# A change to a kernel

A Trainium2 kernel in Tile for eight cores. Each change is traced through the code before it is run; then its result is given, and at the end why.

## The inputs

From the reference program:

~~~python
D_MODEL = 1024
BATCH = 1
SEQ = 512
DEPTH = 1
HEAD_DIM = 64
DSA_HEADS = 8
DSA_LATENT = 128
IDX_HEADS = 8
IDX_DIM = 32
DSA_TOPK_MAX = 256
NSA_HEADS = 8
NSA_KV_HEADS = 2
NSA_GROUP = NSA_HEADS // NSA_KV_HEADS
CMP_LEN = 32
CMP_STRIDE = 16
CMP_HIDDEN = 128
SLC_LEN = 64
SLC_TOPN = 16
WINDOW = 512
FORCE_BONUS = 1e6
Q_BLOCK = 128
D_FF = 4 * D_MODEL
RMS_EPS = 1e-6
NEG_INF = -1e30
WIDTH_A = DSA_HEADS * HEAD_DIM
WIDTH_B = NSA_HEADS * HEAD_DIM
NSA_KV_W = NSA_KV_HEADS * HEAD_DIM
COL_SIZES = (WIDTH_A, DSA_LATENT, IDX_HEADS * IDX_DIM, IDX_DIM, IDX_HEADS,
             WIDTH_B, 6 * NSA_KV_W, 3 * NSA_HEADS, 2 * D_MODEL)
D_IN = WIDTH_A + DSA_LATENT + IDX_HEADS * IDX_DIM + IDX_DIM + IDX_HEADS + WIDTH_B + 6 * NSA_KV_W + 3 * NSA_HEADS + 2 * D_MODEL
kernel_name = "hybrid_dsa_nsa_gated_block"
_drawn_inputs = setup_float32
def setup_float32(seed: int = 0) -> dict:
    key = jax.random.key(0)
    ks = jax.random.split(key, 24)
    f32 = jnp.float32
    L, dh = DEPTH, HEAD_DIM
    def nrm(k, shape, scale):
        return jax.random.normal(k, shape, f32) * scale
    def gain(k, n):
        return 1.0 + 0.05 * jax.random.normal(k, (DEPTH, n), f32)
    return {
        "x": nrm(ks[0], (BATCH, SEQ, D_MODEL), 1.0),
        "g_mix": gain(ks[1], D_MODEL),
        "w_in": nrm(ks[2], (L, D_MODEL, D_IN), D_MODEL ** -0.5),
        "g_q_a": gain(ks[3], dh),
        "g_k_a": gain(ks[4], dh),
        "g_lat_a": gain(ks[5], DSA_LATENT),
        "w_uk_a": nrm(ks[6], (L, DSA_LATENT, dh), DSA_LATENT ** -0.5),
        "w_uv_a": nrm(ks[7], (L, DSA_LATENT, dh), DSA_LATENT ** -0.5),
        "g_q_b": gain(ks[8], dh),
        "g_kc_b": gain(ks[9], dh),
        "g_ks_b": gain(ks[10], dh),
        "g_kw_b": gain(ks[11], dh),
        "pe_cmp_b": nrm(ks[12], (L, CMP_LEN, dh), 0.1),
        "phi_k1_b": nrm(ks[13], (L, CMP_LEN * dh, CMP_HIDDEN), (CMP_LEN * dh) ** -0.5),
        "phi_k2_b": nrm(ks[14], (L, CMP_HIDDEN, dh), CMP_HIDDEN ** -0.5),
        "phi_v1_b": nrm(ks[15], (L, CMP_LEN * dh, CMP_HIDDEN), (CMP_LEN * dh) ** -0.5),
        "phi_v2_b": nrm(ks[16], (L, CMP_HIDDEN, dh), CMP_HIDDEN ** -0.5),
        "w_up_a": nrm(ks[17], (L, WIDTH_A, D_MODEL), WIDTH_A ** -0.5),
        "w_up_b": nrm(ks[18], (L, WIDTH_B, D_MODEL), WIDTH_B ** -0.5),
        "w_out": nrm(ks[19], (L, D_MODEL, D_MODEL), D_MODEL ** -0.5),
        "g_mlp": gain(ks[20], D_MODEL),
        "w_ff1": nrm(ks[21], (L, D_MODEL, D_FF), D_MODEL ** -0.5),
        "w_ff2": nrm(ks[22], (L, D_FF, D_MODEL), D_FF ** -0.5),
    }
def setup_float32(seed=0):
    import zlib
    import numpy as np
    out = dict(_drawn_inputs(seed))
    spreads = {}
    factors = {'g_q_a': 5.941,
     'g_k_a': 7.701,
     'g_lat_a': 3.301,
     'g_q_b': 8.0,
     'g_kc_b': 23.464,
     'g_ks_b': 8.0,
     'g_kw_b': 8.0,
     'pe_cmp_b': 3.113}
    for name, (base, spread) in spreads.items():
        noise = np.random.default_rng([zlib.crc32(name.encode()), seed]).standard_normal(out[name].shape)
        drawn = base * np.exp(spread * noise) if base else spread * noise
        out[name] = __import__('jax').numpy.asarray(drawn.astype(out[name].dtype))
    for name, factor in factors.items():
        out[name] = (out[name] * factor).astype(out[name].dtype)
    return out
def setup_inputs():
    return {k: jnp.asarray(v).astype(jnp.bfloat16) for k, v in setup_float32(0).items()}
~~~

## The kernel

This version passes the check below. Parts that the changes do not touch are left out, as marked.

~~~python
import numpy as np
import ml_dtypes
from contextlib import ExitStack
from concourse import mybir
import concourse.bass as bass
BF = mybir.dt.bfloat16
F16 = mybir.dt.float16
F32 = mybir.dt.float32
ACT = mybir.ActivationFunctionType
ALU = mybir.AluOpType
AX = mybir.AxisListType
NEG = -1e30
EPS = 1e-6
G8 = [list(range(8))]
C8 = ("core_a", "core_b", "hbm")
SYNC = mybir.DependencyInfo(mybir.DependencyClass.Sync, mybir.DependencyReason.DATA)
def input_shard_spec():
    return {
        "w_ff1": (None, None, C8),
        "w_ff2": (None, C8, None),
    }
def _tables():
    bf = ml_dtypes.bfloat16
    p = np.arange(128)
    E = np.zeros((128, 2, 4, 8, 16))
    for half in range(2):
        for i in range(64):
            E[half * 64 + i, half, i // 16, :, i % 16] = 1
    blk64 = np.zeros((128, 128))
    blk64[:64, :64] = 1 / 64
    blk64[64:, 64:] = 1 / 64
    ones128 = np.full((128, 128), 1 / 128)
    hm = np.zeros((8, 16, 8, 3))
    for h in range(8):
        hm[h, :, h, :] = 1
    U = np.zeros((128, 2, 8, 16))
    for c in range(8):
        U[0:2, 0, c, :] = 2.0 ** -(2 * (c % 4) + c // 4 + 1)
        U[0:2, 1, c, :] = 2.0 ** -(c + 1)
    for i in range(16):
        U[2 + i, :, :, i] = 1
    cbf = np.concatenate([blk64, ones128, hm.reshape(128, 24), U.reshape(128, 256), E.reshape(128, 1024)], 1)
    S = np.zeros((128, 64))
    S[p, p % 64] = 1
    swap = np.zeros((128, 128))
    swap[p, (p + 64) % 128] = 1
    cf = np.concatenate([S, swap, np.eye(128), np.concatenate([S.T, 0 * S.T], 0)], 1)
    corebf = np.zeros((8, 128, 544))
    coref = np.zeros((8, 128, 260))
    srel = np.arange(-384, 128)
    for r in range(8):
        corebf[r, 0, :512] = (srel // 128) * 128
        corebf[r, 1, :512] = srel % 128
        for i in range(16):
            corebf[r, 2 + i, :512] = np.where(srel > 8 * i + r, NEG, 0)
        t = 8 * np.arange(64) + r
        c = np.arange(32)
        bad = (16 * c[None] + 31 > t[:, None]) | (c[None] == 31)
        corebf[r, :64, 512:544] = np.where(bad, NEG, 0)
        for half in range(2):
            s = 256 * half + np.arange(256)
            coref[r, half * 64:half * 64 + 64, :256] = np.where(s[None] > t[:, None], NEG, 0)
        tt = 8 * (16 * np.arange(4)[None, None] + np.arange(16)[None, :, None]) + r
        coref[r, :, 256:260] = np.broadcast_to(tt >= 31, (8, 16, 4)).reshape(128, 4)
    return np.eye(128).astype(bf), cbf.astype(bf), cf.astype(np.float32), corebf.astype(bf), coref.astype(np.float32)
def kernel(tc, ins, outs):
    nc = tc.nc
    V, A, T, SP, PL = nc.vector, nc.scalar, nc.tensor, nc.sync, nc.gpsimd
# ... lines 69 to 73 left out
    cbf_d = nc.inline_tensor(cbf_np, name="cbf_d")
# ... lines 75 to 77 left out
    vb_dram = nc.dram_tensor("vb_all", [64, 8, 256], F16)
    va_dram = nc.dram_tensor("va_all", [64, 8, 128], F16)
    with ExitStack() as es:
        P = es.enter_context(tc.sbuf_pool(name="sb", bufs=1))
        W2 = es.enter_context(tc.sbuf_pool(name="w2", bufs=3))
        psA = es.enter_context(tc.psum_pool(name="psA", bufs=2))
        psS = es.enter_context(tc.psum_pool(name="psS", bufs=3))
        psT = es.enter_context(tc.psum_pool(name="psT", bufs=2))
        psO = es.enter_context(tc.psum_pool(name="psO", bufs=1))
        def bank(pool, shape):
            n = int(np.prod(shape[1:]))
            t = pool.tile([128, 512], F32, tag="b", name="ps")
            ap = t[0:shape[0], 0:n]
            if len(shape) == 3:
                ap = ap.rearrange("p (a b) -> p a b", a=shape[1])
            elif len(shape) == 4:
                ap = ap.rearrange("p (a b c) -> p a b c", a=shape[1], b=shape[2])
            return ap
        es2 = ExitStack()
        pe_ = es2.enter_context(tc.sbuf_pool(name="early", bufs=1))
        early = {"xo", "junk", "widx", "wk4", "wkv", "wqb", "wqbp", "hT32", "dg", "kI", "acc"}
        WE = es2.enter_context(tc.sbuf_pool(name="we", bufs=2))
        def sb(name, shape, dt=BF, pool=None):
            return (pool or (pe_ if name in early else P)).tile(shape, dt, name=name)
        xo = sb("xo", [64, 1024])
        SP.dma_start(out=xo[:], in_=x.rearrange("(i r) d -> r i d", r=8)[bass.ds(pid, 1)].rearrange("o i d -> (o i) d"))
        ident_t = sb("ident", [128, 128])
        A.dma_start(out=ident_t[:], in_=id_d[:, :])
        gm = sb("gm", [16, 128])
        A.dma_start(out=gm[0:8, :], in_=ins["g_mix"].rearrange("o (k p) -> (o k) p", p=128))
        A.dma_start(out=gm[8:16, :], in_=ins["g_mlp"].rearrange("o (k p) -> (o k) p", p=128))
        cf = sb("cf", [128, 448], F32)
        wsrc = w_in.rearrange("(k p) c -> p k c", p=128)
        widx = sb("widx", [128, 8, 296])
        SP.dma_start(out=widx[:], in_=wsrc[:, :, 640:936])
        SP.dma_start(out=cf[:], in_=cf_d[:, :])
        gv = sb("gv", [16, 128])
        PL.memset(gv[:], 0.0)
        PL.dma_start(out=gv[0:1, :], in_=ins["g_lat_a"][0:1, :])
        for row, nm in ((1, "g_q_a"), (2, "g_k_a"), (3, "g_q_b"), (4, "g_ks_b"), (5, "g_kw_b"), (6, "g_kc_b")):
            PL.dma_start(out=gv[row:row + 1, :].rearrange("o (a b) -> o a b", a=2),
                         in_=ins[nm][0:1, :].unsqueeze(1).to_broadcast([1, 2, 64]))
        coref = sb("coref", [128, 260], F32)
        cbf = sb("cbf", [128, 1560])
        corebf = sb("corebf", [128, 544])
        bulk = []
        keep = {}
        def load(out, in_, after=None, small=False):
            d = SP.dma_start(out=out, in_=in_)
            if small:
                return
            n = 2 if "late" in keep else 3
            if len(bulk) >= n:
                tc.add_manual_dep(d.ins, bulk[-n].ins.name, SYNC, reason="throttle")
            if after is not None:
                tc.add_manual_dep(d.ins, after.ins.name, SYNC, reason="order")
            bulk.append(d)
        wkv = sb("wkv", [128, 8, 792])
        wc = sb("wc", [128, 8, 128])
        wqa = sb("wqa", [128, 8, 512])
        wukv = sb("wukv", [128, 2, 64])
        w1 = sb("w1", [128, 2, 4, 128])
        pe2 = sb("pe2", [4, 2, 64])
        wqb = sb("wqb", [128, 8, 512])
        w2 = sb("w2", [128, 2, 64])
        wgm = sb("wgm", [128, 8, 256])
        wup = sb("wup", [128, 2, 4, 1024])
        load(wkv[:, 0:2, 256:], wsrc[:, 0:2, 1704:2240])
        def loads2(after):
            for k in (2, 4, 6):
                load(wkv[:, k:k + 2, 256:], wsrc[:, k:k + 2, 1704:2240], after)
            SP.dma_start(out=coref[:], in_=coref_d[bass.ds(pid, 1), :, :].rearrange("o p c -> (o p) c"))
            load(cbf[:, 0:536], cbf_d[:, 0:536])
            for k in range(0, 8, 2):
                load(wqb[:, k:k + 2], wsrc[:, k:k + 2, 936:1448])
            load(corebf[:], corebf_d[bass.ds(pid, 1), :, :].rearrange("o p c -> (o p) c"), small=True)
            load(cbf[:, 536:1048], cbf_d[:, 536:1048], small=True)
            for k in range(0, 8, 4):
                load(wkv[:, k:k + 4, 0:256], wsrc[:, k:k + 4, 1448:1704])
            pesrc = ins["pe_cmp_b"][0].rearrange("(l r) d -> r l d", r=8)[bass.ds(pid, 1)].rearrange("o l d -> (o l) d")
            SP.dma_start(out=pe2[:], in_=pesrc.unsqueeze(1).to_broadcast([4, 2, 64]))
            for kv, nm in enumerate("kv"):
                src = ins["phi_%s1_b" % nm][0].rearrange("(l r d) h -> r d l h", l=4, r=8)[bass.ds(pid, 1)].rearrange("o d l h -> (o d) l h")
                for s in range(2):
                    load(w1[64 * s:64 * s + 64, kv], src, small=True)
            load(cbf[:, 1048:], cbf_d[:, 1048:])
            load(wc[:], wsrc[:, :, 512:640])
            SP.dma_start(out=wukv[:, 0], in_=ins["w_uk_a"][0])
            SP.dma_start(out=wukv[:, 1], in_=ins["w_uv_a"][0])
            SP.dma_start(out=w2[:, 0], in_=ins["phi_k2_b"][0])
            SP.dma_start(out=w2[:, 1], in_=ins["phi_v2_b"][0])
            load(wgm[:], wsrc[:, :, bass.ds(pid * 256 + 2240, 256)])
        def loads3():
            for k in range(0, 8, 2):
                load(wqa[:, k:k + 2], wsrc[:, k:k + 2, 0:512])
            srcb = ins["w_up_b"][0].rearrange("(s q d) c -> s d q c", s=2, q=4, d=64)
            for s in range(2):
                load(wup[64 * s:64 * s + 64, 1], srcb[s])
            srca = ins["w_up_a"][0].rearrange("(q p) c -> p q c", q=4)
            for q in range(0, 4, 2):
                load(wup[:, 0, q:q + 2], srca[:, q:q + 2])
        ident = ident_t[:]
        blk64 = cbf[:, 0:128]
        ones128 = cbf[:, 128:256]
        hm = cbf[:, 256:280]
        U = cbf[:, 280:536].rearrange("p (m c) -> p m c", m=2)
        Eg = cbf[:, 536:1048].rearrange("p (g c) -> p g c", g=4)
        Eh = cbf[:, 536:1560].rearrange("p (h g c) -> p h g c", h=2, g=4)
        Sf = cf[:, 0:64]
        swapf = cf[:, 64:192]
        identf = cf[:, 192:320]
        dupf = cf[0:64, 320:448]
        Tpos = corebf[:, 0:512]
        cmask = corebf[0:64, 512:543]
# ... lines 192 to 194 left out
        KT = sb("KT", [128, 8, 2, 64], F16)
        KTa = sb("KTa", [128, 8, 64], F16)
        zall = sb("zall", [128, 8, 124], F16)
        hall = sb("hall", [128, 8, 8, 64], F16)
        gall = sb("gall", [128, 8, 2, 64])
        xall = [sb("xall%d" % i, [128, 8, 8, 32]) for i in range(2)]
# ... lines 201 to 211 left out
        sems = iter(cc.sems)
        def gather(dst, src, pat, rearr=False):
            s = next(sems)
            kw = {"rearrange" if rearr else "repeat": pat}
            inc = cc.remote_dma_broadcast_einops(dst, src, remote_sem=s, **kw)
            cc.wait_inc(s, inc, acquire=[dst])
        A2A = "R p S f -> S p R f"
# ... lines 219 to 221 left out
        V.memset(epst[:], EPS)
        onet = sb("onet", [128, 1], F32)
        V.memset(onet[:], 1.0)
        onesf_t = sb("onesf", [128, 128], F32)
        V.memset(onesf_t[:], 1.0)
        onesf = onesf_t[:]
        BDi = sb("BDi", [128, 4, 2, 2, 64])
        PL.memset(BDi[:], 0.0)
        qbd = {}
        for nm in "ab":
            qbd[nm] = sb("bh" + nm, [128, 4, 2, 4, 16], F16)
            PL.memset(qbd[nm][:], 0.0)
        gps = bank(psT, [128, 16])
        T.matmul(gps, lhsT=gm[:], rhs=ident[0:16, 0:16], start=True, stop=True)
        xps = bank(psT, [128, 8, 64])
        for k in range(8):
            T.matmul(xps[:, k, :], lhsT=xo[:, 128 * k:128 * k + 128], rhs=ident[0:64, 0:64], start=True, stop=True)
        junk = sb("junk", [64, 1024])
        ss = sb("ss", [64, 1], F32)
        A.activation(out=junk[:], in_=xo[:], func=ACT.Square, accum_out=ss[:])
        gT = sb("gT", [128, 16], F32)
        V.tensor_copy(gT[:], gps)
        hT32 = sb("hT32", [128, 8, 64], F32)
        V.tensor_tensor(out=hT32[:], in0=xps, in1=gT[:, 0:8].unsqueeze(2).to_broadcast([128, 8, 64]), op=ALU.mult)
        rr = sb("rr", [64, 1], F32)
        A.activation(out=rr[:], in_=ss[:], func=ACT.Ln, scale=1.0 / 1024, bias=epst[0:64, :])
        A.activation(out=rr[:], in_=rr[:], func=ACT.Exp, scale=-0.5)
        hhi = sb("hhi", [128, 8, 64])
        A.copy(hhi[:], hT32[:])
        dg = sb("dg", [64, 64], F32)
        V.tensor_scalar(out=dg[:], in0=ident[0:64, 0:64], scalar1=rr[:], scalar2=None, op0=ALU.mult)
# ... lines 253 to 255 left out
        T.matmul(rps, lhsT=onesf[0:64, :], rhs=dg[:], start=True, stop=True)
        R = sb("R", [128, 64], F32)
        hlo = sb("hlo", [128, 8, 64])
        V.tensor_tensor(out=hlo[:], in0=hT32[:], in1=hhi[:], op=ALU.subtract)
        V.tensor_copy(R[:], rps)
        xT = sb("xT", [128, 8, 64])
        A.copy(xT[:], xps)
        def proj(out, lhs, hs=None):
            hs = hs or (hhi, hlo)
            n = 8 * len(hs)
            i = 0
            for h in hs:
                for k in range(8):
                    T.matmul(out, lhsT=lhs(k), rhs=h[:, k, :], start=(i == 0), stop=(i == n - 1))
                    i += 1
        def proj_tok(out, rhs, hs):
            n = 8 * len(hs)
            i = 0
            for h in hs:
                for k in range(8):
                    T.matmul(out, lhsT=h[:, k, :], rhs=rhs(k), start=(i == 0), stop=(i == n - 1))
                    i += 1
        def rstd(out, ps):
            A.activation(out=out, in_=ps, func=ACT.Ln, bias=epst[:])
            A.activation(out=out, in_=out, func=ACT.Exp, scale=-0.5)
        def sigm(out, e, in_, scale):
            A.activation(out=e, in_=in_, func=ACT.Exp, scale=-scale)
            PL.tensor_scalar(out=e, in0=e, scalar1=1e18, scalar2=None, op0=ALU.min)
            A.activation(out=e, in_=e, func=ACT.Ln, bias=onet[0:e.shape[0], :])
            A.activation(out=out, in_=e, func=ACT.Exp, scale=-1.0)
# ... lines 286 to 290 left out
        V.tensor_tensor(out=kI[:], in0=kps, in1=R[:], op=ALU.mult)
        kI2 = sb("kI2", [128, 2, 64])
        V.tensor_copy(kI2[:, 0], kI[:])
        kdone = V.tensor_tensor(out=kI2[:, 1], in0=kI[:], in1=kI2[:, 0], op=ALU.subtract)
        gather(kIall[:], kI2[:], "R p a f -> S p R a f")
        loads2(kdone)
        def warm(n, rhs):
            wb = bank(psT, [128, 512])
            for _ in range(n):
                T.matmul(wb, lhsT=ident, rhs=rhs, start=True, stop=True)
        for q in range(2):
            qps = bank(psS, [128, 64])
            proj(qps, lambda k: widx[:, k, 128 * q:128 * q + 128])
            for h4 in range(4):
                sl = slice(32 * h4, 32 * h4 + 32)
                A.copy(BDi[sl, 2 * q + h4 // 2, 0, h4 % 2, :], qps[sl])
            for h4 in range(4):
                sl = slice(32 * h4, 32 * h4 + 32)
                V.tensor_tensor(out=BDi[sl, 2 * q + h4 // 2, 1, h4 % 2, :], in0=qps[sl], in1=BDi[sl, 2 * q + h4 // 2, 0, h4 % 2, :], op=ALU.subtract)
        w8 = bank(psS, [8, 64])
        proj(w8, lambda k: widx[:, k, 288:296])
        w8s = sb("w8s", [8, 2, 64], F32)
        A.copy(w8s[:], w8.unsqueeze(1).to_broadcast([8, 2, 64]))
        hr = sb("hr", [128, 8, 64], F16)
        PL.tensor_tensor(out=hr[:], in0=hT32[:], in1=R[:].unsqueeze(1).to_broadcast([128, 8, 64]), op=ALU.mult)
        acc = sb("acc", [128, 512], F32)
        for pr in range(4):
# ... lines 318 to 321 left out
            if pr == 0:
                wps = bank(psT, [128, 4, 2])
                T.matmul(wps.rearrange("p a b -> p (a b)"), lhsT=w8s[:].rearrange("p a b -> p (a b)"), rhs=identf[0:8, 0:8], start=True, stop=True)
                wp = sb("wp", [128, 4], F32)
                V.tensor_copy(wp[0:64, :], wps[0:64, :, 0])
                V.tensor_copy(wp[64:128, :], wps[64:128, :, 1])
                gvp = bank(psT, [128, 16])
                T.matmul(gvp, lhsT=gv[:], rhs=ident[0:16, 0:16], start=True, stop=True)
            rl = WE.tile([128, 512], F32, tag="rl", name="rl")
            A.activation(out=rl[:], in_=lps, func=ACT.Relu)
            if pr == 0:
                V.tensor_scalar(out=acc[:], in0=rl[:], scalar1=wp[:, 0:1], scalar2=None, op0=ALU.mult)
            else:
                V.scalar_tensor_tensor(out=acc[:], in0=rl[:], scalar=wp[:, pr:pr + 1], in1=acc[:], op0=ALU.mult, op1=ALU.add)
        gvT = sb("gvT", [128, 16], F32)
        A.copy(gvT[:], gvp)
        kg = sb("kg", [128, 4], F32)
        for j, (a, b) in enumerate(((2, 1), (4, 3), (5, 3), (6, 3))):
            PL.tensor_scalar(out=kg[:, j:j + 1], in0=gvT[:, a:a + 1], scalar1=gvT[:, b:b + 1], scalar2=0.125,
                             op0=ALU.mult, op1=ALU.mult)
        KTo = sb("KTo", [128, 2, 64], F16)
        KTao = sb("KTao", [128, 64], F16)
        Co = sb("Co", [128, 2, 64], F16)
        Vo = sb("Vo", [64, 384], F16)
        sqk = sb("sqk", [128, 3, 64])
        rk = sb("rk", [128, 3, 64], F32)
        HR = (hr,)
        wqbp = sb("wqbp", [128, 8, 4, 2, 64])
        wq2 = wqb[:].rearrange("p k (s q d) -> p s k q d", s=2, q=4)
        def perm(k):
            for h in range(2):
                (PL if h and k < 6 else V).tensor_copy(wqbp[:, k:k + 2, :, h, :], wq2[:, h, k:k + 2])
        perm(0)
        swp = bank(psA, [128, 2, 64])
        proj(swp[:, 0, :], lambda k: wkv[:, k, 256:384], HR)
        proj(swp[:, 1, :], lambda k: wkv[:, k, 512:640], HR)
        A.activation(out=sqk[:, 1:3], in_=swp, func=ACT.Square)
        sps = bank(psS, [128, 256])
        for half in range(2):
            T.matmul(sps[64 * half:64 * half + 64, :], lhsT=Sf, rhs=acc[:, 256 * half:256 * half + 256], start=True, stop=True)
        sc = sb("sc", [128, 256], F32)
        V.tensor_tensor(out=sc[:], in0=sps, in1=caus0, op=ALU.add)
# ... lines 364 to 371 left out
        def tk(n):
            for _ in range(n):
                if tkq:
                    tkq.pop(0)()
        def merge(sc):
            tps = bank(psT, [128, 128])
            T.matmul(tps, lhsT=swapf, rhs=m8[:], start=True, stop=True)
            tm = sb("tm", [128, 128], F32)
            V.tensor_tensor(out=tm[:], in0=m8[:], in1=tps[:, ::-1], op=ALU.max)
            thr = sb("thr", [128, 1], F32)
            V.tensor_reduce(out=thr[:], in_=tm[:], axis=AX.X, op=ALU.min)
            mneg = sb("mneg", [128, 256])
            V.tensor_scalar(out=mneg[:], in0=sc[:], scalar1=thr[:], scalar2=NEG, op0=ALU.is_lt, op1=ALU.mult)
            return mneg
        rq = {nm: sb("rq" + nm, [128, 4, 64], F32) for nm in "ab"}
        def q1(nm, ps):
            sq = sb("sq" + nm, [128, 4, 64])
            A.activation(out=sq[:], in_=ps, func=ACT.Square)
            return sq
        def q2(nm, sq):
            ps = bank(psO if nm == "a" else psT, [128, 4, 64])
            T.matmul(ps, lhsT=blk64, rhs=sq[:], start=True, stop=True)
            rstd(rq[nm][:], ps)
        def q3(nm, ps):
            for s in range(2):
                sl = slice(64 * s, 64 * s + 64)
                V.tensor_tensor(out=qbd[nm][sl, :, s], in0=ps[sl].rearrange("p q (g i) -> p g q i", g=4),
                                in1=rq[nm][sl].rearrange("p q (g i) -> p g q i", g=4), op=ALU.mult)
        vsp = bank(psA, [64, 2, 128])
        proj_tok(vsp, lambda k: wkv[:, k, 256:768].rearrange("p (a b) -> p a b", b=128)[:, 1::2, :], HR)
        k2 = bank(psT, [128, 2, 64])
        T.matmul(k2, lhsT=blk64, rhs=sqk[:, 1:3], start=True, stop=True)
        rstd(rk[:, 1:3], k2)
        tk(1)
# ... lines 406 to 414 left out
        tk(1)
        gbp = bank(psT, [64, 24])
        proj_tok(gbp, lambda k: wkv[:, k, 768:792], HR)
        gbs = sb("gbs", [64, 24])
        A.copy(gbs[:], gbp)
        qbps = bank(psO, [128, 4, 64])
        for q in range(4):
            proj(qbps[:, q, :], lambda k: wqbp[:, k, q].rearrange("p s d -> p (s d)"), HR)
        tk(2)
        sqb = q1("b", qbps)
        q2("b", sqb)
        gep = bank(psT, [128, 4, 24])
        for g in range(4):
            T.matmul(gep[:, g, :], lhsT=Eg[0:64, g, :], rhs=gbs[:], start=True, stop=True)
        gm1 = sb("gm1", [128, 4, 24], F32)
        V.tensor_tensor(out=gm1[:], in0=gep, in1=hm.unsqueeze(1).to_broadcast([128, 4, 24]), op=ALU.mult)
        gs = sb("gs", [128, 4, 3], F32)
        V.tensor_reduce(out=gs[:], in_=gm1[:].rearrange("p g (h m) -> p g m h", m=3), axis=AX.X, op=ALU.add)
        cmp_ps = bank(psA, [128, 2, 64])
        for j in range(2):
            proj(cmp_ps[:, j, :], lambda k: wkv[:, k, 128 * j:128 * j + 128], HR)
        pep = bank(psT, [128, 4])
        T.matmul(pep, lhsT=pe2[:].rearrange("p b d -> p (b d)"), rhs=ident[0:4, 0:4], start=True, stop=True)
        peT = sb("peT", [128, 4])
        q3("b", qbps)
        tk(2)
        gate = sb("gate", [128, 4, 3], F32)
        gse = sb("gse", [128, 4, 3], F32)
        sigm(gate[:], gse[:], gs[:], 1.0)
        zo = sb("zo", [128, 2, 2, 31], F16)
        bia = sb("bia", [128, 2], F32)
        def zmm():
            zb_ = [bank(psA, [128, 64]) for _ in range(2)]
            zp = [z_[:, 0:62].rearrange("p (a c) -> p a c", a=2) for z_ in zb_]
            bps = zb_[0][:, 62:64]
            for s in range(2):
                sl = slice(64 * s, 64 * s + 64)
                for kv in range(2):
                    for l in range(4):
                        T.matmul(zp[s][:, kv], lhsT=w1[sl, kv, l, :], rhs=Co[sl, kv, l:l + 61:2], start=(l == 0), stop=(l == 3))
                if s == 0:
                    for kv in range(2):
                        for l in range(4):
                            T.matmul(bps[:, kv:kv + 1], lhsT=w1[0:64, kv, l, :], rhs=peT[0:64, l:l + 1], start=(l == 0), stop=(l == 3))
            V.tensor_copy(bia[:], bps)
            for s in range(2):
                V.tensor_tensor(out=zo[:, :, s], in0=zp[s], in1=bia[:].unsqueeze(2).to_broadcast([128, 2, 31]), op=ALU.add)
            gather(zall[:], zo[:].rearrange("p a b c -> p (a b c)"), "R p f -> S p R f")
        A.copy(Co[:], cmp_ps)
        A.copy(peT[:], pep)
        es2.close()
        late = es.enter_context(tc.sbuf_pool(name="late", bufs=1, reuse_waits="tile"))
        Vt = sb("Vt", [128, 4, 384], F16)
        SP.dma_start(out=Vt[:, :, 128:384], in_=vb_dram[:, :, :].rearrange("(j i) r f -> (i r) j f", j=4))
        loads3()
        qa, qb = qbd["a"], qbd["b"]
        ca = {}
        def lat1():
            gather(hall[:], hr[:], "R p k f -> S p R k f")
            wuk2 = sb("wuk2", [128, 2, 64])
            PL.tensor_copy(wuk2[:], wukv[:, 0].unsqueeze(1).to_broadcast([128, 2, 64]))
            cps = bank(psO, [128, 64])
            proj(cps, lambda k: wc[:, k, :], HR)
            pc = sb("pc", [128, 64], F32)
            V.tensor_copy(pc[:], cps)
            sqc = sb("sqc", [128, 64])
            PL.tensor_tensor(out=sqc[:], in0=pc[:], in1=pc[:], op=ALU.mult)
            ca.update(wuk2=wuk2, pc=pc, sqc=sqc)
        def lat2():
            c2 = bank(psO, [128, 64])
            T.matmul(c2, lhsT=ones128, rhs=ca["sqc"][:], start=True, stop=True)
            rc = sb("rc", [128, 64], F32)
            rstd(rc[:], c2)
            ca["rc"] = rc
        def lat2b():
            chi = sb("chi", [128, 64], F16)
            V.scalar_tensor_tensor(out=chi[:], in0=ca["pc"][:], scalar=gvT[:, 0:1], in1=ca["rc"][:], op0=ALU.mult, op1=ALU.mult)
            ca["chi"] = chi
        def lat3():
            kap = bank(psO, [128, 64])
            T.matmul(kap, lhsT=ca["wuk2"][:].rearrange("p a b -> p (a b)"), rhs=ca["chi"][:], start=True, stop=True)
            pka = sb("pka", [128, 64], F32)
            A.copy(pka[:], kap)
            PL.tensor_tensor(out=sqk[:, 0], in0=pka[:], in1=pka[:], op=ALU.mult)
            ca["pka"] = pka
            vap = bank(psA, [64, 128])
            T.matmul(vap, lhsT=ca["chi"][:], rhs=wukv[:, 1].unsqueeze(1).to_broadcast([128, 2, 64]), start=True, stop=True)
            A.copy(Vo[:, 0:128], vap)
            gather(va_dram[:, :, :], Vo[:, 0:128], "R p f -> S p R f")
        def lat4():
            k2a = bank(psO, [128, 64])
            T.matmul(k2a, lhsT=blk64, rhs=sqk[:, 0], start=True, stop=True)
            rstd(rk[:, 0], k2a)
        def lat4b():
            V.scalar_tensor_tensor(out=KTao[:], in0=ca["pka"][:], scalar=kg[:, 0:1], in1=rk[:, 0], op0=ALU.mult, op1=ALU.mult)
            gather(KTa[:], KTao[:], "R p f -> S p R f")
        def qa1():
            qaps = bank(psA, [128, 4, 64])
            for q in range(4):
                proj(qaps[:, q, :], lambda k: wqa[:, k, 128 * q:128 * q + 128], HR)
            ca["qa"] = sb("qas", [128, 4, 64], F32)
            A.copy(ca["qa"][:], qaps)
            ca["sqa"] = q1("a", qaps)
        def qa2():
            q2("a", ca["sqa"])
        def qa3():
            q3("a", ca["qa"][:])
        oT = sb("oT", [128, 2, 4, 64], F16)
        def qg(b, g):
            return b[:, g].rearrange("p s q i -> p (s q i)")
        def compressed1():
            cs = bank(psT, [128, 4, 32])
            for g in range(4):
                o = cs[:, g, 0:31]
                T.matmul(o, lhsT=qg(qb, g), rhs=keep["kc"][:], start=True, stop=False)
                T.matmul(o, lhsT=Eg[0:64, g, :], rhs=cmask, start=False, stop=True)
            cm = sb("cm", [128, 4], F32)
            V.tensor_reduce(out=cm[:], in_=cs[:, :, 0:31], axis=AX.X, op=ALU.max, negate=True)
            ce = sb("ce", [128, 4, 31], F32)
            csum = sb("csum", [128, 4], F32)
            keep["cp"] = (cm, ce, csum, cs)
        def compressed2():
            cm, ce, csum, cs = keep["cp"]
            for g in range(4):
                A.activation(out=ce[:, g], in_=cs[:, g, 0:31], func=ACT.Exp, bias=cm[:, g:g + 1], accum_out=csum[:, g:g + 1])
        def compressed2b():
            cm, ce, csum, cs = keep["cp"]
            V.reciprocal(csum[:], csum[:])
            cw = sb("cw", [128, 4], F32)
            V.tensor_tensor(out=cw[:], in0=csum[:], in1=gate[:, :, 0], op=ALU.mult)
            V.tensor_tensor(out=cw[:], in0=cw[:], in1=rowv, op=ALU.mult)
            cp = sb("cp", [128, 4, 31], F16)
            V.tensor_tensor(out=cp[:], in0=ce[:], in1=cw[:].unsqueeze(2).to_broadcast([128, 4, 31]), op=ALU.mult)
            keep["p"] = cp
        def compressed3(Ob):
            cp = keep["p"]
            ctp = bank(psT, [31, 4, 128])
            for g in range(4):
                T.matmul(ctp[:, g], lhsT=cp[:, g], rhs=ident, start=True, stop=True)
            cpt = sb("cpt", [31, 4, 128], F16)
            A.copy(cpt[:], ctp)
            keep["cpt"] = cpt
        def compressed4(Ob):
            cpt = keep["cpt"]
            T.matmul(Ob, lhsT=keep["vc"][:].rearrange("p a b -> p (a b)"), rhs=cpt[:], start=False, stop=True, skip_group_check=True)
        def scores(q, mi, g, s, stop):
            s3 = s.rearrange("p (i r) -> p i r", r=8)
            k = KT[:, :, mi - 1, 0:16 * (g + 1)] if mi else KTa[:, :, 0:16 * (g + 1)]
            T.matmul(s, lhsT=U[:, min(mi, 1)], rhs=Tpos[:, 384 - 128 * g:512], start=True, stop=False, skip_group_check=True)
            T.matmul(s3, lhsT=qg(q, g), rhs=k.rearrange("p r i -> p i r"), start=False, stop=stop, skip_group_check=True)
        def soft1(s, g, W2=W2):
            n = 128 * (g + 1)
            nm = W2.tile([128, 1], F32, tag="nm", name="nm")
            V.tensor_reduce(out=nm[:], in_=s, axis=AX.X, op=ALU.max, negate=True)
            pt = W2.tile([128, 512], F16, tag="pt", name="pt")
            sm = W2.tile([128, 1], F32, tag="sm", name="sm")
            A.activation(out=pt[:, 0:n], in_=s, func=ACT.Exp, bias=nm[:], accum_out=sm[:])
            return pt, sm
        def soft2(sm, g, gidx, W2=W2):
            rs = W2.tile([128, 1], F32, tag="rs", name="rs")
            V.reciprocal(rs[:], sm[:])
            dw = W2.tile([128, 128], F16, tag="dw", name="dw")
            if gidx is None:
                V.tensor_scalar(out=dw[:], in0=ident, scalar1=rs[:], scalar2=None, op0=ALU.mult)
            else:
                PL.tensor_scalar(out=dw[:], in0=ident, scalar1=rs[:], scalar2=gate[:, g, gidx:gidx + 1], op0=ALU.mult, op1=ALU.mult)
            return dw
        def transp(pt, dw, g, PT, eng, pool=psT):
            tp = bank(pool, [128, g + 1, 128])
            for j in range(g + 1):
                T.matmul(tp[:, j], lhsT=pt[:, 128 * j:128 * j + 128], rhs=dw[:], start=True, stop=True)
            eng(PT[:, 0:g + 1, g, :], tp)
        PTs = {mi: sb("PT%d" % mi, [128, 4, 4, 128], F16) for mi in (1, 2)}
        PTs[0] = PTs[1]
        def attend_b(units, pre, extra):
            st = []
            n = len(units)
            for u in range(n + 2):
                if u >= 2:
                    mi, g, pt, sm, dw = st[u - 2]
                    transp(pt, dw, g, PTs[mi], A.copy)
                if 1 <= u <= n:
                    mi, g, pt, sm, _ = st[u - 1]
                    st[u - 1] = (mi, g, pt, sm, soft2(sm, g, mi))
                if u < n:
                    mi, g = units[u]
                    s = bank(psS, [128, 128 * (g + 1)])
                    scores(qb, mi, g, s, True)
                    st.append((mi, g) + soft1(s, g) + (None,))
                if u >= 2 and st[u - 2][1] == 0:
                    mi = st[u - 2][0]
                    if mi == 1:
                        keep["Ob"] = bank(psO, [128, 4, 128])
                    O = keep["Ob"]
                    for j in range(4):
                        T.matmul(O[:, j:4], lhsT=Vt[:, j, 128 * mi:128 * mi + 128], rhs=PTs[mi][:, j, j:4, :],
                                 start=(mi == 1 and j == 0), stop=(j == 3), skip_group_check=True)
                for f in pre.get(u, ()):
                    f()
                tk(3)
                for f in extra.get(u, ()):
                    f()
        def dsa_scores():
            ts = []
            for g in range(4):
                s = bank(psS if g else psA, [128, 128 * (g + 1)])
                scores(qa, 0, g, s, False)
                ts.append(s)
            return ts
        W4 = es.enter_context(tc.sbuf_pool(name="w4", bufs=4))
        st = {}
        def dsa_soft1(g):
            st[g] = soft1(keep["ts"][g], g, W4)
        def dsa_mask():
            sel = keep["mneg"]
            for g in (3, 2, 1, 0):
                n = 128 * (g + 1)
                for half in range(2):
                    lo, hi = 256 * half, min(256 * half + 256, n)
                    if hi > lo:
                        T.matmul(keep["ts"][g][:, lo:hi], lhsT=Eh[:, half, g, :], rhs=sel[:, 0:hi - lo],
                                 start=False, stop=(hi == n), skip_group_check=True)
        def dsa_tr(g, dws, eng, pool):
            transp(st[g][0], dws[g], g, PTs[0], eng, pool)
        def pv(O, g):
            for j in range(g + 1):
                T.matmul(O[:, g], lhsT=Vt[:, j, 0:128], rhs=PTs[0][:, j, g, :], start=(j == 0), stop=(j == g), skip_group_check=True)
        def heads(O, g, cp_):
            for s in range(2):
                sl = slice(64 * s, 64 * s + 64)
                cp_(oT[sl, 0, :, 16 * g:16 * g + 16], O[sl, g, 64 * s:64 * s + 64].rearrange("p (q i) -> p q i", q=4))
        def out_heads(m, O, cps_):
            for s in range(2):
                sl = slice(64 * s, 64 * s + 64)
                cps_[s](oT[sl, m].rearrange("p q (g i) -> p g q i", g=4),
                        O[sl, :, 64 * s:64 * s + 64].rearrange("p g (q i) -> p g q i", q=4))
        z, zz = (sb(n, [128, 124], F32) for n in ("z", "zz"))
        ge = sb("ge", [128, 2, 62], F16)
        def za():
            zp = bank(psA, [128, 124])
            for r in range(8):
                T.matmul(zp, lhsT=ident, rhs=zall[:, r, :], start=(r == 0), stop=(r == 7))
            A.copy(z[:], zp)
            A.activation(out=zz[:], in_=zp, func=ACT.Square)
            PL.tensor_scalar(out=zz[:], in0=zz[:], scalar1=0.044715, scalar2=1.0, op0=ALU.mult, op1=ALU.add)
            PL.tensor_tensor(out=zz[:], in0=zz[:], in1=z[:], op=ALU.mult)
        def zb():
            A.activation(out=zz[:], in_=zz[:], func=ACT.Exp, scale=-2 * 0.7978845608028654)
            PL.tensor_scalar(out=zz[:], in0=zz[:], scalar1=1e18, scalar2=1.0, op0=ALU.min, op1=ALU.add)
        def zc():
            V.reciprocal(zz[:], zz[:])
            V.tensor_tensor(out=ge[:].rearrange("p a b -> p (a b)"), in0=zz[:], in1=z[:], op=ALU.mult)
        pkc = sb("pkc", [128, 31], F32)
        sqkc = sb("sqkc", [128, 31])
        def kc1():
            kcp = bank(psT, [128, 31])
            for s in range(2):
                T.matmul(kcp[64 * s:64 * s + 64], lhsT=w2[:, 0], rhs=ge[:, 0, 31 * s:31 * s + 31], start=True, stop=True)
            vcp = bank(psT, [31, 2, 64])
            for s in range(2):
                T.matmul(vcp[:, s], lhsT=ge[:, 1, 31 * s:31 * s + 31], rhs=w2[:, 1], start=True, stop=True)
            A.copy(pkc[:], kcp)
            A.activation(out=sqkc[:], in_=pkc[:], func=ACT.Square)
            vc = sb("vc", [31, 2, 64], F16)
            A.copy(vc[:], vcp)
            keep["vc"] = vc
        def kc2():
            kp = bank(psT, [128, 31])
            T.matmul(kp, lhsT=blk64, rhs=sqkc[:], start=True, stop=True)
            rkc = sb("rkc", [128, 31], F32)
            rstd(rkc[:], kp)
            keep["rkc"] = rkc
        def table():
            nc.scalar.preload_act_table_set("exp_and_others")
        def kc3():
            rkc = keep["rkc"]
            kch = sb("kch", [128, 31], F16)
            V.scalar_tensor_tensor(out=kch[:], in0=pkc[:], scalar=kg[:, 3:4], in1=rkc[:], op0=ALU.mult, op1=ALU.mult)
            keep["kc"] = kch
# ... lines 694 to 697 left out
        def gates(lo):
            for n in range(lo, lo + 4):
                e, k = n // 8, n % 8
                if k == 0:
                    gps_.append(bank(psA, [128, 8, 64]))
                T.matmul(gps_[e], lhsT=wgm[:, k, 128 * e:128 * e + 128], rhs=hall[:, :, k, :], start=(k == 0), stop=(k == 7))
        def tanhs():
            for e in range(2):
                A.activation(out=th[e][:], in_=gps_[e], func=ACT.Tanh, scale=0.5)
        def sgs():
            for e in range(2):
                V.tensor_scalar(out=sg[:, :, e, :], in0=th[e][:], scalar1=1.0, scalar2=None, op0=ALU.add)
            gather(gall[:].rearrange("p r e i -> p r (e i)"), sg[:].rearrange("p r e i -> p r (e i)"), A2A, rearr=True)
        def dts():
            keep["ts"] = dsa_scores()
        def mrg():
            tk(31)
            keep["mneg"] = merge(sc)
        def g4(n):
            return lambda: gates(4 * n)
        attend_b([(mi, g) for mi in (1, 2) for g in (3, 2, 1, 0)],
                 {2: [lat2b]},
                 {0: [lat1], 1: [lat2, zmm], 2: [lat3], 3: [lat4, za, zb, qa1], 4: [lat4b, qa2, g4(0)], 5: [zc, qa3, kc1, g4(1)],
                  6: [kc2, table, g4(2)],
                  7: [g4(3), kc3, compressed1, compressed2, tanhs, mrg, sgs],
                  8: [dts, dsa_mask, compressed2b, lambda: [dsa_soft1(g) for g in (3, 2, 1, 0)]]})
        SP.dma_start(out=Vt[:, :, 0:128], in_=va_dram[:, :, :].rearrange("(j i) r f -> (i r) j f", j=4))
        keep["late"] = 1
        wout = sb("wout", [128, 8, 1024], pool=late)
        for k in range(0, 8, 2):
            load(wout[:, k:k + 2], ins["w_out"][0].rearrange("(k p) c -> p k c", p=128)[:, k:k + 2])
        wf1 = sb("wf1", [128, 8, 512], pool=late)
        for k in range(0, 8, 4):
            load(wf1[:, k:k + 4], ins["w_ff1"][0].rearrange("(k p) c -> p k c", p=128)[:, k:k + 4])
        wf2 = sb("wf2", [128, 4, 1024], pool=late)
        for k in range(0, 4, 2):
            load(wf2[:, k:k + 2], ins["w_ff2"][0].rearrange("(k p) c -> p k c", p=128)[:, k:k + 2])
        def up(j, pool):
            ps = bank(pool, [128, 8, 64])
            for cb in range(8):
                for q in range(4):
                    T.matmul(ps[:, cb, :], lhsT=wup[:, j, q, 128 * cb:128 * cb + 128], rhs=oT[:, j, q, :], start=(q == 0), stop=(q == 3))
            return ps
        gatesT = gall[:].rearrange("p (j r) e i -> p j (r e) i", j=2)
# ... lines 742 to 759 left out
        V.tensor_tensor(out=mb[:], in0=gatesT[:, 1], in1=upb, op=ALU.mult)
# ... lines 761 to 779 left out
        A.activation(out=x1sq[:], in_=xb[:], func=ACT.Square)
# ... lines 781 to 784 left out
        V.tensor_scalar(out=r2o[:], in0=s1p, scalar1=0.125, scalar2=EPS, op0=ALU.mult, op1=ALU.add)
# ... lines 786 to 793 left out
        def ff1(th, f):
            fp = bank(psA, [128, 8, 32])
            for k in range(8):
                T.matmul(fp, lhsT=wf1[:, k, 128 * f:128 * f + 128], rhs=xall[th][:, :, k, :], start=(k == 0), stop=(k == 7))
            ur = W2.tile([128, 8, 32], F32, tag="ur", name="ur")
            A.activation(out=ur[:], in_=fp, func=ACT.Relu)
            us = W2.tile([128, 8, 32], F32, tag="us", name="us")
            V.tensor_tensor(out=us[:], in0=ur[:], in1=r2all[:, :, 32 * th:32 * th + 32], op=ALU.mult)
            V.tensor_tensor(out=uT[th][:, f].rearrange("p (b a) -> p a b", a=8), in0=us[:], in1=ur[:], op=ALU.mult)
# ... lines 803 to 814 left out
        def residual(th):
            ps = bank(psO, [128, 2, 128])
            xn = sb("xn%d" % th, [128, 32, 8], F32, pool=late)
            PL.tensor_copy(xn[:], xres[th][:].rearrange("p a b -> p b a"))
            for j in range(2):
                T.transpose(ps[:, j], xn[:, 16 * j:16 * j + 16].rearrange("p a b -> p (a b)"), identf)
            t = sb("x1t%d" % th, [128, 2, 128], F32, pool=late)
            A.copy(t[:], ps)
            return t
        def finish(th, js, src, dstall):
            n = len(js)
            yp = bank(psT, [128, n, 128])
# ... lines 827 to 851 left out
~~~

## The check

Each version is built for the chip and then run in the instruction-level simulator with its race detector on. The run must end, and the outputs must be finite and agree with the reference within bounds. A version can fail by a data race, a semaphore race, a deadlock, NaN or inf, wrong values, a read of memory that it has not written, or a refusal by the build. The simulator fills memory that was never written with NaN and refuses most reads of bytes that still belong to an earlier tile. Tile gives a tile its slot at its first write; tiles of one tag take their slots in the order in which the code first writes them, while other ready work may be reordered; a deadlock over slots is found when the kernel is built.

## Change 1, to the kernel above

~~~diff
--- before.py
+++ after.py
@@ -22,10 +22,6 @@
 def _tables():
     bf = ml_dtypes.bfloat16
     p = np.arange(128)
-    E = np.zeros((128, 2, 4, 8, 16))
-    for half in range(2):
-        for i in range(64):
-            E[half * 64 + i, half, i // 16, :, i % 16] = 1
     blk64 = np.zeros((128, 128))
     blk64[:64, :64] = 1 / 64
     blk64[64:, 64:] = 1 / 64
@@ -39,7 +35,7 @@
         U[0:2, 1, c, :] = 2.0 ** -(c + 1)
     for i in range(16):
         U[2 + i, :, :, i] = 1
-    cbf = np.concatenate([blk64, ones128, hm.reshape(128, 24), U.reshape(128, 256), E.reshape(128, 1024)], 1)
+    cbf = np.concatenate([blk64, ones128, hm.reshape(128, 24), U.reshape(128, 256)], 1)
     S = np.zeros((128, 64))
     S[p, p % 64] = 1
     swap = np.zeros((128, 128))
@@ -118,7 +114,7 @@
             PL.dma_start(out=gv[row:row + 1, :].rearrange("o (a b) -> o a b", a=2),
                          in_=ins[nm][0:1, :].unsqueeze(1).to_broadcast([1, 2, 64]))
         coref = sb("coref", [128, 260], F32)
-        cbf = sb("cbf", [128, 1560])
+        cbf = sb("cbf", [128, 536])
         corebf = sb("corebf", [128, 544])
         bulk = []
         keep = {}
@@ -126,7 +122,7 @@
             d = SP.dma_start(out=out, in_=in_)
             if small:
                 return
-            n = 2 if "late" in keep else 3
+            n = 3 if es2 is not None and "loop" not in keep else 2
             if len(bulk) >= n:
                 tc.add_manual_dep(d.ins, bulk[-n].ins.name, SYNC, reason="throttle")
             if after is not None:
@@ -136,8 +132,8 @@
         wc = sb("wc", [128, 8, 128])
         wqa = sb("wqa", [128, 8, 512])
         wukv = sb("wukv", [128, 2, 64])
-        w1 = sb("w1", [128, 2, 4, 128])
-        pe2 = sb("pe2", [4, 2, 64])
+        w1 = sb("w1", [64, 2, 4, 128])
+        pe2 = sb("pe2", [4, 64])
         wqb = sb("wqb", [128, 8, 512])
         w2 = sb("w2", [128, 2, 64])
         wgm = sb("wgm", [128, 8, 256])
@@ -147,29 +143,26 @@
             for k in (2, 4, 6):
                 load(wkv[:, k:k + 2, 256:], wsrc[:, k:k + 2, 1704:2240], after)
             SP.dma_start(out=coref[:], in_=coref_d[bass.ds(pid, 1), :, :].rearrange("o p c -> (o p) c"))
-            load(cbf[:, 0:536], cbf_d[:, 0:536])
+            load(cbf[:], cbf_d[:, :])
             for k in range(0, 8, 2):
                 load(wqb[:, k:k + 2], wsrc[:, k:k + 2, 936:1448])
             load(corebf[:], corebf_d[bass.ds(pid, 1), :, :].rearrange("o p c -> (o p) c"), small=True)
-            load(cbf[:, 536:1048], cbf_d[:, 536:1048], small=True)
             for k in range(0, 8, 4):
                 load(wkv[:, k:k + 4, 0:256], wsrc[:, k:k + 4, 1448:1704])
             pesrc = ins["pe_cmp_b"][0].rearrange("(l r) d -> r l d", r=8)[bass.ds(pid, 1)].rearrange("o l d -> (o l) d")
-            SP.dma_start(out=pe2[:], in_=pesrc.unsqueeze(1).to_broadcast([4, 2, 64]))
+            SP.dma_start(out=pe2[:], in_=pesrc)
             for kv, nm in enumerate("kv"):
                 src = ins["phi_%s1_b" % nm][0].rearrange("(l r d) h -> r d l h", l=4, r=8)[bass.ds(pid, 1)].rearrange("o d l h -> (o d) l h")
-                for s in range(2):
-                    load(w1[64 * s:64 * s + 64, kv], src, small=True)
-            load(cbf[:, 1048:], cbf_d[:, 1048:])
+                load(w1[:, kv], src, small=True)
             load(wc[:], wsrc[:, :, 512:640])
             SP.dma_start(out=wukv[:, 0], in_=ins["w_uk_a"][0])
             SP.dma_start(out=wukv[:, 1], in_=ins["w_uv_a"][0])
             SP.dma_start(out=w2[:, 0], in_=ins["phi_k2_b"][0])
             SP.dma_start(out=w2[:, 1], in_=ins["phi_v2_b"][0])
             load(wgm[:], wsrc[:, :, bass.ds(pid * 256 + 2240, 256)])
-        def loads3():
+        def loads3(after):
             for k in range(0, 8, 2):
-                load(wqa[:, k:k + 2], wsrc[:, k:k + 2, 0:512])
+                load(wqa[:, k:k + 2], wsrc[:, k:k + 2, 0:512], after)
             srcb = ins["w_up_b"][0].rearrange("(s q d) c -> s d q c", s=2, q=4, d=64)
             for s in range(2):
                 load(wup[64 * s:64 * s + 64, 1], srcb[s])
@@ -181,8 +174,9 @@
         ones128 = cbf[:, 128:256]
         hm = cbf[:, 256:280]
         U = cbf[:, 280:536].rearrange("p (m c) -> p m c", m=2)
-        Eg = cbf[:, 536:1048].rearrange("p (g c) -> p g c", g=4)
-        Eh = cbf[:, 536:1560].rearrange("p (h g c) -> p h g c", h=2, g=4)
+        Et = sb("Et", [128, 2, 4, 8, 16])
+        Eh = Et[:].rearrange("p h g a c -> p h g (a c)")
+        Eg = Eh[:, 0]
         Sf = cf[:, 0:64]
         swapf = cf[:, 64:192]
         identf = cf[:, 192:320]
@@ -227,6 +221,7 @@
         onesf = onesf_t[:]
         BDi = sb("BDi", [128, 4, 2, 2, 64])
         PL.memset(BDi[:], 0.0)
+        PL.memset(Et[:], 0.0)
         qbd = {}
         for nm in "ab":
             qbd[nm] = sb("bh" + nm, [128, 4, 2, 4, 16], F16)
@@ -307,6 +302,9 @@
             for h4 in range(4):
                 sl = slice(32 * h4, 32 * h4 + 32)
                 V.tensor_tensor(out=BDi[sl, 2 * q + h4 // 2, 1, h4 % 2, :], in0=qps[sl], in1=BDi[sl, 2 * q + h4 // 2, 0, h4 % 2, :], op=ALU.subtract)
+        for h in range(2):
+            sl = slice(64 * h, 64 * h + 64)
+            V.tensor_copy(Et[sl, h], ident[sl, sl].rearrange("p (g i) -> p g i", g=4).unsqueeze(2).to_broadcast([64, 4, 8, 16]))
         w8 = bank(psS, [8, 64])
         proj(w8, lambda k: widx[:, k, 288:296])
         w8s = sb("w8s", [8, 2, 64], F32)
@@ -341,7 +339,7 @@
                              op0=ALU.mult, op1=ALU.mult)
         KTo = sb("KTo", [128, 2, 64], F16)
         KTao = sb("KTao", [128, 64], F16)
-        Co = sb("Co", [128, 2, 64], F16)
+        Co = sb("Co", [64, 4, 64], F16)
         Vo = sb("Vo", [64, 384], F16)
         sqk = sb("sqk", [128, 3, 64])
         rk = sb("rk", [128, 3, 64], F32)
@@ -389,7 +387,7 @@
             A.activation(out=sq[:], in_=ps, func=ACT.Square)
             return sq
         def q2(nm, sq):
-            ps = bank(psO if nm == "a" else psT, [128, 4, 64])
+            ps = bank(psT, [128, 4, 64])
             T.matmul(ps, lhsT=blk64, rhs=sq[:], start=True, stop=True)
             rstd(rq[nm][:], ps)
         def q3(nm, ps):
@@ -430,12 +428,12 @@
         V.tensor_tensor(out=gm1[:], in0=gep, in1=hm.unsqueeze(1).to_broadcast([128, 4, 24]), op=ALU.mult)
         gs = sb("gs", [128, 4, 3], F32)
         V.tensor_reduce(out=gs[:], in_=gm1[:].rearrange("p g (h m) -> p g m h", m=3), axis=AX.X, op=ALU.add)
-        cmp_ps = bank(psA, [128, 2, 64])
-        for j in range(2):
-            proj(cmp_ps[:, j, :], lambda k: wkv[:, k, 128 * j:128 * j + 128], HR)
-        pep = bank(psT, [128, 4])
-        T.matmul(pep, lhsT=pe2[:].rearrange("p b d -> p (b d)"), rhs=ident[0:4, 0:4], start=True, stop=True)
-        peT = sb("peT", [128, 4])
+        cmp_ps = bank(psA, [64, 4, 64])
+        for j in range(4):
+            proj(cmp_ps[:, j, :], lambda k: wkv[:, k, 64 * j:64 * j + 64], HR)
+        pep = bank(psT, [64, 4])
+        T.matmul(pep, lhsT=pe2[:], rhs=ident[0:4, 0:4], start=True, stop=True)
+        peT = sb("peT", [64, 4])
         q3("b", qbps)
         tk(2)
         gate = sb("gate", [128, 4, 3], F32)
@@ -444,33 +442,28 @@
         zo = sb("zo", [128, 2, 2, 31], F16)
         bia = sb("bia", [128, 2], F32)
         def zmm():
-            zb_ = [bank(psA, [128, 64]) for _ in range(2)]
-            zp = [z_[:, 0:62].rearrange("p (a c) -> p a c", a=2) for z_ in zb_]
-            bps = zb_[0][:, 62:64]
-            for s in range(2):
-                sl = slice(64 * s, 64 * s + 64)
-                for kv in range(2):
-                    for l in range(4):
-                        T.matmul(zp[s][:, kv], lhsT=w1[sl, kv, l, :], rhs=Co[sl, kv, l:l + 61:2], start=(l == 0), stop=(l == 3))
-                if s == 0:
-                    for kv in range(2):
-                        for l in range(4):
-                            T.matmul(bps[:, kv:kv + 1], lhsT=w1[0:64, kv, l, :], rhs=peT[0:64, l:l + 1], start=(l == 0), stop=(l == 3))
+            z_ = bank(psA, [128, 126])
+            zp, bps = z_[:, 0:124].rearrange("p (a c) -> p a c", a=2), z_[:, 124:126]
+            for kv in range(2):
+                for l in range(4):
+                    T.matmul(zp[:, kv].rearrange("p (s c) -> p s c", s=2), lhsT=w1[:, kv, l, :],
+                             rhs=Co[:, 2 * kv:2 * kv + 2, l:l + 61:2], start=(l == 0), stop=(l == 3))
+                for l in range(4):
+                    T.matmul(bps[:, kv:kv + 1], lhsT=w1[:, kv, l, :], rhs=peT[:, l:l + 1], start=(l == 0), stop=(l == 3))
             V.tensor_copy(bia[:], bps)
-            for s in range(2):
-                V.tensor_tensor(out=zo[:, :, s], in0=zp[s], in1=bia[:].unsqueeze(2).to_broadcast([128, 2, 31]), op=ALU.add)
+            zod = V.tensor_tensor(out=zo[:].rearrange("p a s c -> p a (s c)"), in0=zp, in1=bia[:].unsqueeze(2).to_broadcast([128, 2, 62]), op=ALU.add)
             gather(zall[:], zo[:].rearrange("p a b c -> p (a b c)"), "R p f -> S p R f")
+            gather(hall[:], hr[:], "R p k f -> S p R k f")
+            loads3(zod)
         A.copy(Co[:], cmp_ps)
         A.copy(peT[:], pep)
         es2.close()
         late = es.enter_context(tc.sbuf_pool(name="late", bufs=1, reuse_waits="tile"))
         Vt = sb("Vt", [128, 4, 384], F16)
         SP.dma_start(out=Vt[:, :, 128:384], in_=vb_dram[:, :, :].rearrange("(j i) r f -> (i r) j f", j=4))
-        loads3()
         qa, qb = qbd["a"], qbd["b"]
         ca = {}
         def lat1():
-            gather(hall[:], hr[:], "R p k f -> S p R k f")
             wuk2 = sb("wuk2", [128, 2, 64])
             PL.tensor_copy(wuk2[:], wukv[:, 0].unsqueeze(1).to_broadcast([128, 2, 64]))
             cps = bank(psO, [128, 64])
@@ -519,6 +512,7 @@
             q2("a", ca["sqa"])
         def qa3():
             q3("a", ca["qa"][:])
+        keep["loop"] = 1
         oT = sb("oT", [128, 2, 4, 64], F16)
         def qg(b, g):
             return b[:, g].rearrange("p s q i -> p (s q i)")
@@ -660,10 +654,11 @@
             PL.tensor_tensor(out=zz[:], in0=zz[:], in1=z[:], op=ALU.mult)
         def zb():
             A.activation(out=zz[:], in_=zz[:], func=ACT.Exp, scale=-2 * 0.7978845608028654)
-            PL.tensor_scalar(out=zz[:], in0=zz[:], scalar1=1e18, scalar2=1.0, op0=ALU.min, op1=ALU.add)
+            PL.tensor_scalar(out=zz[:], in0=zz[:], scalar1=1e18, scalar2=None, op0=ALU.min)
         def zc():
-            V.reciprocal(zz[:], zz[:])
-            V.tensor_tensor(out=ge[:].rearrange("p a b -> p (a b)"), in0=zz[:], in1=z[:], op=ALU.mult)
+            A.activation(out=zz[:], in_=zz[:], func=ACT.Ln, bias=onet[:])
+            A.activation(out=zz[:], in_=zz[:], func=ACT.Exp, scale=-1.0)
+            PL.tensor_tensor(out=ge[:].rearrange("p a b -> p (a b)"), in0=zz[:], in1=z[:], op=ALU.mult)
         pkc = sb("pkc", [128, 31], F32)
         sqkc = sb("sqkc", [128, 31])
         def kc1():
@@ -717,9 +712,9 @@
             return lambda: gates(4 * n)
         attend_b([(mi, g) for mi in (1, 2) for g in (3, 2, 1, 0)],
                  {2: [lat2b]},
-                 {0: [lat1], 1: [lat2, zmm], 2: [lat3], 3: [lat4, za, zb, qa1], 4: [lat4b, qa2, g4(0)], 5: [zc, qa3, kc1, g4(1)],
-                  6: [kc2, table, g4(2)],
-                  7: [g4(3), kc3, compressed1, compressed2, tanhs, mrg, sgs],
+                 {0: [zmm, lat1], 1: [lat2], 2: [lat3, za], 3: [lat4, zb], 4: [lat4b, zc, g4(0)], 5: [kc1, qa1, g4(1)],
+                  6: [kc2, qa2, table, g4(2)],
+                  7: [g4(3), qa3, kc3, compressed1, compressed2, tanhs, mrg, sgs],
                   8: [dts, dsa_mask, compressed2b, lambda: [dsa_soft1(g) for g in (3, 2, 1, 0)]]})
         SP.dma_start(out=Vt[:, :, 0:128], in_=va_dram[:, :, :].rearrange("(j i) r f -> (i r) j f", j=4))
         keep["late"] = 1
~~~

### Trace

1. Hunks in order.
 - `E` leaves `_tables`. The `cbf` constant and tile shrink from 1560 to 536 columns.
 - `load` picks `n` by `"loop"` instead of `"late"`.
 - `w1` becomes [64,2,4,128], `pe2` [4,64], and their loads lose the duplicate halves.
 - `loads3` takes `after`.
 - `Et` [128,2,4,8,16] replaces the table columns under `Eg` and `Eh`: one Pool memset, two Vector copies.
 - `Co` becomes [64,4,64], `peT` [64,4], `cmp_ps` [64,4,64].
 - `q2` always uses psT.
 - `zmm` uses one psA bank, and now also issues the `hall` gather and `loads3(zod)`.
 - `zb`/`zc` use Ln and Exp instead of reciprocal.
 - The `attend_b` schedule moves `zmm`, `za`, `zc`, `qa1`, `qa2` and `qa3`.

2. Does `Et` equal the old table? The old line sets `E[half*64+i, half, i//16, :, i%16] = 1`. The copy for h takes `ident[sl, sl]`, 64 by 64, split to [64,4,16], unsqueezed to [64,4,1,16] and broadcast to [64,4,8,16]. Row 64h+i holds a one at column 16g+c only if i = 16g+c, so g = i//16 and c = i%16, for all eight a. For h=1, i=37: g=2, c=5, as before. The off blocks `Et[0:64,1]` and `Et[64:128,0]` keep the memset zeros, so the full-height `lhsT=Eh[:, half, g, :]` in `dsa_mask` reads no unwritten byte.

3. Is the write order of `Et` held? `PL.memset(Et[:], 0.0)` precedes both `V.tensor_copy(Et[sl, h], ...)` in code and overlaps them, so Tile derives the write-after-write wait. `ident` arrives by DMA into a tracked tile. The first reader, `gep` with `Eg[0:64, g, :]`, comes later in code. `Eg = Eh[:, 0]` is [128,4,128], the old first-half view. Each copy reads and writes the same start partition (0 or 64), with a partition dim plus three free dims. Legal.

4. Who still reads `cbf` beyond 536? The printed aliases are `0:128`, `128:256`, `256:280` and `280:536`. The constant has 128+128+24+256 = 536 columns, and `load(cbf[:], cbf_d[:, :])` fills them all.

5. Is the Python state sound? `es2` is an `ExitStack`, never None, so `n` is 3 until `keep["loop"] = 1`, set before `attend_b`. `loads3` then runs with n=2, with `bulk` already longer than 2. Each throttle edge points to an earlier load.

6. Could `zod` make a cycle? The wqa loads wait for `zod`, which needs `w1`, `Co`, `peT` and `bia`. Those come from `loads2` and the projections, none depending on wqa or wup. The Vt load issued before them on SP waits for the vb gather, which needs no `loads3` data in the printed code. `zmm` runs at u=0, while `wqa` is first read by `qa1` at u=5 and `wup` in `up` after the loop. Writers precede readers in code, and no edge closes a ring.

7. Does the compressed projection keep its meaning? Formerly j covered columns 128j with partition halves s. Now j = 2kv+s covers columns 64j, so `Co[:, 2kv+s]` is the old `Co[64s:64s+64, kv]`. For l=0 the slice is 0:61:2, 31 positions; for l=3 it is 3:64:2, last index 63, inside 64. The rhs is [64,2,31] and the output is 62 columns viewed as [128,2,31]. `w1[:, kv, l, :]` has 64 contraction rows, matching. Both old copies of w1 held the same source.

8. Do the PSUM groups destroy each other in `zmm`? One bank holds columns 0:62 and 62:124 for zp, 124 and 125 for bps. The order is zp0 (four matmuls), bps0, zp1, bps1. By the Trainium skill's page "PSUM — Partial Sum Buffer", a start clears bits of the whole bank but not data, and harms only a group still open. Each group's fourth matmul is issued before the next start, and matmuls complete in program order. All four results survive. `cmp_ps` likewise runs its four groups one after another.

9. Do the consumers of that bank agree? `bia` takes [128,2]. `zod` writes `zo` as [128,2,62] from zp plus `bia` broadcast over 62, giving zo[:, kv, s, c], the old layout. One PSUM tensor input, one SBUF input: legal on Vector. The gather flattens to 124, as `zall` expects.

10. Is `peT` right? `lhsT=pe2[:]` is [4,64], rhs [4,4], out [64,4]; `A.copy(peT[:], pep)` fits. The `bps` matmul contracts 64 rows against `peT[:, l:l+1]`. The old code used rows 0:64 as well.

11. Does the moved hall gather clash? `hr` is written by Pool far earlier and lies in P, as does `hall`, so no other tile's bytes are involved. Each gather takes a fresh `next(sems)`. zall now draws its semaphore before hall, in the same program order on all eight cores; the number of draws is unchanged.

12. Can psA (two banks) deadlock? `zmm` takes one at u=0, freed by `bia` and `zod`. At u=2 `vap` and then `zp` are freed by ACT reads. At u=4 `g4(0)` opens gates e=0, held until `tanhs` at u=7. At u=5 `qa1` takes the other, freed by `A.copy` and Square. At u=6 `g4(2)` opens e=1 there. At u=7 both are read by `tanhs`, and at u=8 `dts` takes one. `qaps` needs only wqa and `hr`, so it drains before e=1 asks.

13. Does psO (one bank) block? `lat1` to `lat4` use it at u=0 to 3. `Ob` is opened at u=5, when `st[3]` has g=0, and is held on. `q2("a")` at u=6 in psO would then wait on Ob, but the new line names psT. There it follows `kp`, freed by `rstd`, and is itself freed by `rstd(rq)`. `compressed1` holds one psT bank from u=7 only until `compressed2` reads it, and `merge` uses psT after that.

14. Does the data order of the a-heads hold? `qa1` at u=5, `qa2` at 6, `qa3` at 7, `dts` at 8. `q3` gets `ca["qa"][:]` and `rq["a"]`, both written before. `zb` at 3 follows `za` at 2; `zc` at 4 precedes `kc1` at 5, which reads `ge`; `kc2` at 6 precedes `kc3` at 7.

15. Is the new sigmoid finite? e is capped at 1e18; Ln(e+1) is at most about 41.5; Exp of its negative is at least about 1e-18, so 1/(1+e) is reproduced. `onet[:]` is [128,1] and set to 1. Pool touches only SBUF here (`zz`, `z`, `ge`). `table` runs after `qa2`'s Ln in code, and the functions after it at u=7 are Exp and Tanh, which the Trainium skill's page "ScalarE: Activation LUTs" places in `exp_and_others`.

16. Space: `cbf` loses 2048 bytes per partition and `Et` adds 2048. `Co` grows by 256, `pe2` falls by 128. The growth is about 128 bytes.

17. Weighing: no fault came out of any step. The riskiest new access is the single-bank `zmm` with four groups, closed by each group's last matmul being issued before the next `start`. After it comes `q2("a")` beside `Ob`, closed by `bank(psT, [128, 4, 64])`. What remains is a small tightness in space or accuracy that the printed lines do not show. The forecast is a pass.

Verdict before the run: it passes the check (chance of passing: 84 in 100).

### Result

The version passed the check.

## Why change 1 passed

A near version deadlocked:

~~~text
concourse.bass_interp.DeadlockException: Deadlock detected!
Tile ps_870 (needed by I-871, InstMatmult from kernel.py::391) is waiting for a slot of tag 'b' of pool 'psO' (bufs=1); all of that tag's slots are held by ps_785.
If the tiles on a line above must be live at the same time, raise bufs= for their tag or give some of them another tag.
Core 0, ins I-872, InstActivation from kernel.py::274 deadlocked waiting for instruction I-871, InstMatmult from kernel.py::391 to complete in instruction I-872
Core 0, ins I-873, InstActivation from kernel.py::275 deadlocked waiting for instruction I-872, InstActivation from kernel.py::274 to complete in instruction I-873
[cut]
~~~

From that version to this one:

~~~diff
--- before.py
+++ after.py
@@ -388,5 +388,5 @@
             return sq
         def q2(nm, sq):
-            ps = bank(psO if nm == "a" else psT, [128, 4, 64])
+            ps = bank(psT, [128, 4, 64])
             T.matmul(ps, lhsT=blk64, rhs=sq[:], start=True, stop=True)
             rstd(rq[nm][:], ps)
~~~

The easiest place to break is psO, which has `bufs=1`. `lat1` to `lat4` use it at u=0 to u=3. `keep["Ob"] = bank(psO, [128, 4, 128])` takes it at u=5 and keeps it past u=9, where the mi=2 matmuls still accumulate into `Ob`. The change moves `qa2` from u=4 to u=6. With the older `bank(psO if nm == "a" else psT, [128, 4, 64])`, `q2("a")` at u=6 asks for the held slot. `ps = bank(psT, [128, 4, 64])` avoids that: `kp`, used just before, is freed by its `rstd`, and this bank by `rstd(rq[nm][:], ps)`.

The near version's message fits. ps_870, needed by matmul I-871, waits for tag 'b' of psO, held by ps_785. Line 391 is the matmul of `q2` in the diff above. Tiles of one tag are first written in code order, and the psO tile before that of `q2("a")` is `Ob`, so ps_785 is `Ob`. Activations I-872 and I-873, by their lines the Ln and Exp of `rstd`, wait behind it. `Ob` is not released before its mi=2 matmuls at u=9, which stand after I-871 in the code. They also need `transp` copies that the code issues on the Scalar engine after I-872 and I-873; the message is cut before it shows that part of the ring. In the kernel before the change the psO choice was safe because u=4 precedes `Ob`. The deciding rule comes from the code's buffer count and the message: while all slots of its tag are held, a tile waits until one is released, and this becomes a deadlock when that release needs work held behind the waiting instruction.

The trace in hindsight. The forecast was right. Step 13 decided it: it places `Ob` at u=5, `q2("a")` at u=6, and says the old choice "would then wait on Ob". The near version's message confirms that wait and shows it ends in deadlock. Step 17 lists this bank only after `zmm`, yet names the closing line. The recounts agree: 536 columns, 31 positions ending at index 63, psA use from u=0 to u=8, growth of 128 bytes. Step 6 rests partly on the left-out vb gather. The pass settles its doubt about a ring, and the space and accuracy doubts of step 17, for the simulator and build; no run on a chip is shown.

To carry over. When a helper that takes a PSUM bank moves later in a pipelined schedule, list the long-lived tiles of that pool and check whether one is already open at the new step and needs later work on an engine the helper blocks.
